# A change to a kernel

A Trainium2 kernel in raw Bass. Each change is traced through the code before it is run; then its result is given, and at the end why.

## The inputs

From the reference program:

~~~python
D_MODEL = 1024
BATCH = 1
SEQ = 512
DEPTH = 1
DEC_BATCH = 8
DEC_SEQ = 4
PAST_LEN = 2048
PAGE_SIZE = 128
SSD_HEADS = 8
SSD_HEAD_DIM = 64
SSD_INNER = SSD_HEADS * SSD_HEAD_DIM
SSD_GROUPS = 2
SSD_STATE = 128
SSD_CONV = 4
SSD_CHUNK = 128
CONV_DIM = SSD_INNER + 2 * SSD_GROUPS * SSD_STATE
ATT_HEADS = 8
ATT_HEAD_DIM = 64
ATT_INNER = ATT_HEADS * ATT_HEAD_DIM
IDX_HEADS = 8
IDX_DIM = 64
TOPK_MAX = 256
Q_BLOCK = 128
N_BUCKETS = 32
MAX_DISTANCE = 128
MEM_TOKENS = 256
MEM_HEADS = 4
MEM_HEAD_DIM = 128
MEM_INNER = MEM_HEADS * MEM_HEAD_DIM
PEER_HEADS = 8
PEER_KEYS = 128
PEER_EXPERTS = PEER_KEYS * PEER_KEYS
PEER_HALF = 128
PEER_QDIM = 2 * PEER_HALF
PEER_TOPK = 16
PEER_BLOCK = 128
MIX_WIDTH = SSD_INNER + ATT_INNER
IN_SPLITS = (SSD_INNER, CONV_DIM, SSD_HEADS, ATT_INNER, ATT_INNER, ATT_INNER, IDX_HEADS * IDX_DIM, IDX_DIM, IDX_HEADS)
IN_COLS = sum(IN_SPLITS)
ALPHA = (2.0 * DEPTH) ** 0.25
BETA = (8.0 * DEPTH) ** -0.25
LN_EPS = 1e-5
~~~

The reference program's inputs, by name, type and shape:

~~~text
x_prompt: float32 [1, 512, 1024]
mem_prompt: float32 [1, 256, 1024]
x_sample: float32 [8, 4, 1024]
cache_k: float32 [161, 128, 8, 64]
cache_v: float32 [161, 128, 8, 64]
cache_kidx: float32 [161, 128, 64]
cache_mem_k: float32 [8, 256, 4, 128]
cache_mem_v: float32 [8, 256, 4, 128]
state_ssm: float32 [8, 8, 64, 128]
state_conv: float32 [8, 3, 1024]
page_table: int32 [8, 16]
w_in: float32 [1024, 3664]
conv_w: float32 [4, 1024]
conv_b: float32 [1024]
dt_bias: float32 [8]
a_log: float32 [8]
d_skip: float32 [8]
ssd_norm_w: float32 [512]
rel_bias: float32 [32, 8]
w_out: float32 [1024, 1024]
ln1_g: float32 [1024]
ln1_b: float32 [1024]
w_cq: float32 [1024, 512]
w_ck: float32 [1024, 512]
w_cv: float32 [1024, 512]
w_co: float32 [512, 1024]
ln2_g: float32 [1024]
ln2_b: float32 [1024]
peer_wq: float32 [1024, 2048]
peer_subkeys: float32 [8, 2, 128, 128]
peer_u: float32 [16384, 1024]
peer_v: float32 [16384, 1024]
ln3_g: float32 [1024]
ln3_b: float32 [1024]
~~~

## The kernel

This version passes the check below. Parts that the changes do not touch are left out, as marked.

~~~python
from contextlib import ExitStack
import numpy as np
import concourse.bass as bass
from concourse import mybir
F32 = mybir.dt.float32
F32R = mybir.dt.float32r
I32 = mybir.dt.int32
U32 = mybir.dt.uint32
ALU = mybir.AluOpType
ACT = mybir.ActivationFunctionType
AX_X = mybir.AxisListType.X
P = 128
D = 1024
KD = D // P
SEQ, NB, TS = 512, 8, 4
NS = NB * TS
NT = SEQ + NS
HALF = NT // 2
NTILE = SEQ // P + 1
STILE = NTILE - 1
H, HD = 8, 64
CONV = 1024
NPAGE, PAGE = 16, 128
PAST = NPAGE * PAGE
NKEY = PAST + NS
NBUCKET = 32
MH, MD, MEM = 4, 128, 256
PH, NKEYS, TOPK = 8, 128, 16
ALPHA = 2.0 ** 0.25
EPS = 1e-5
NOT_SELECTED = -1e30
NOT_CAUSAL = -2e38
PICKED = -3e38
OFF_Z, OFF_XBC, OFF_DT, OFF_Q, OFF_K, OFF_V, OFF_QI, OFF_KI, OFF_WI = (
    0, 512, 1536, 1544, 2056, 2568, 3080, 3592, 3656)
B_XBC, B_Q, B_K, B_QI, B_KI, NBLK = 0, 8, 12, 16, 20, 21
S_DT, S_KI, S_WI, NSMALL = 0, 8, 72, 80
VEC = {}
_at = 0
for _name, _n in (("ssd_norm_w", 512), ("dt_bias", H), ("a_log", H), ("d_skip", H), ("bias_far", H)):
    VEC[_name] = (_at, _n)
    _at += _n
NVEC = _at
def rows(t):
    return P if t < STILE else NS
def cols(t):
    return slice(t * P, t * P + rows(t))
class Link:
    def __init__(self, eng, own):
        self.eng, self.own, self.count = eng, own, {}
    def count_up(self, ins, sem):
        self.count[id(sem)] = self.count.get(id(sem), 0) + 1
        ins.then_inc(sem, 1)
    def __call__(self, ins, sem=None):
        sem = self.own if sem is None else sem
        self.count_up(ins, sem)
        self.eng.wait_ge(sem, self.count[id(sem)])
class Ctx:
    def __init__(self, nc, A):
        self.nc, self.A = nc, A
        self.stack, self.sems = ExitStack(), []
        self.psum = self.stack.enter_context(nc.psum_tensor("psum", [P, 8, 512], F32))
        self.bank = [self.psum[:, i] for i in range(8)]
    def pair(self, i):
        return self.psum[:, 2 * i:2 * i + 2, 0:HALF]
    def keep(self, stack, name, shape, side="left"):
        return stack.enter_context(self.nc.sbuf_tensor(name, shape, F32, side=side))
    def sem(self, name, software_dma=False):
        s = self.nc.alloc_semaphore(name)
        if not software_dma:
            self.sems.append(s)
        return s
    def reset_semaphores(self):
        spans = []
        for num in sorted(s.num for s in self.sems):
            if spans and spans[-1][1] == num:
                spans[-1][1] = num + 1
            else:
                spans.append([num, num + 1])
        with self.nc.Block() as block:
            @block.gpsimd
            def _(pool):
                for lo, hi in spans:
                    pool.sem_clear(range(lo, hi))
        for s in self.sems:
            self.nc.release_semaphore(s)
        self.sems = []
def stage_project(c):
    nc, A, bank = c.nc, c.A, c.bank
    RING = 4
    with ExitStack() as es:
        def sb(name, shape, dt=F32):
            return es.enter_context(nc.sbuf_tensor(name, shape, dt))
        xT = sb("xT", [P, KD, NT])
        wblk = sb("wblk", [P, RING, KD, P])
        wrow = sb("wrow", [P, 2, KD, 512])
        wsmall = sb("wsmall", [P, KD, NSMALL])
        krow = sb("krow", [P, 2, NTILE, P])
        crow = sb("crow", [NS + 3, CONV])
        x_in, small_in, state_in = c.sem("x_in"), c.sem("wsmall_in"), c.sem("state_conv_in")
# ... lines 101 to 106 stand in the diff
        NROW = 3 * NTILE
        with nc.Block() as block:
            @block.sync
            def _(sp):
                sp.dma_start(xT[:], A["xT"]).then_inc(x_in, 16)
                for j in range(NBLK):
                    if j >= RING:
                        sp.wait_ge(blk_mm, j - RING + 1)
                    sp.dma_start(wblk[:, j % RING], A["w_blk"][j]).then_inc(blk_in[j % RING], 16)
                    if j == 2:
                        sp.dma_start(c.convin_s[:, :, :, 0:3], A["state_convT"]).then_inc(state_in, 16)
                for i in range(2):
                    sp.dma_start(wrow[:, i], A["w_row"][i]).then_inc(row_in[i], 16)
                sp.dma_start(wsmall[:], A["w_small"]).then_inc(small_in, 16)
                sp.wait_ge(state_in, 16)
            @block.tensor
            def _(pe):
                pe.wait_ge(x_in, 16)
                for j in range(NBLK):
# ... lines 126 to 150 stand in the diff
                        pe.wait_ge(row_in[i], 16)
                    else:
                        pe.wait_ge(small_in, 16)
# ... lines 154 to 160 stand in the diff
                        width = 512 if i < 2 else NSMALL
                        for k in range(KD):
                            last = nc.tensor.matmul(bank[n % 4][0:rows(t), 0:width], xT[:, k, cols(t)],
                                                    w[:, k, 0:width], start=k == 0, stop=k == KD - 1)
                        last.then_inc(row_mm, 1)
                        n += 1
            @block.scalar
# ... lines 168 to 185 stand in the diff
                        act.wait_ge(row_mm, n + 1)
                        dst = (c.z, c.v, c.small)[i]
                        nc.scalar.activation(dst[0:rows(t), t], bank[n % 4][0:rows(t), 0:dst.shape[2]],
                                             ACT.Copy).then_inc(row_ev, 1)
                        n += 1
# ... lines 191 to 223 stand in the diff
                pool.wait_ge(blk_dve, B_Q)
                pool.dma_start(A["conv_p"][0], crow[0:3, :]).then_inc(store, 16)
# ... lines 226 to 232 stand in the diff
                    pool.dma_start(A["k_s"][:, o:o + P], krow[0:NS, j % 2, STILE]).then_inc(kst[j % 2], 16)
                pool.wait_ge(row_ev, NROW)
                pool.dma_start(A["v_p"].rearrange("(t p) n -> p t n", p=P), c.v[:, 0:STILE]).then_inc(store, 16)
                pool.dma_start(A["v_s"], c.v[0:NS, STILE]).then_inc(store, 16)
                pool.dma_start(A["kidx_p"].rearrange("(t p) n -> p t n", p=P),
                               c.small[:, 0:STILE, S_KI:S_KI + HD]).then_inc(store, 16)
                pool.dma_start(A["kidx_s"], c.small[0:NS, STILE, S_KI:S_KI + HD]).then_inc(store, 16)
                pool.wait_ge(store, 16 * (1 + NB + 4))
                pool.wait_ge(kst[0], 64)
                pool.wait_ge(kst[1], 64)
def stage_ssd(c):
    nc, A, bank = c.nc, c.A, c.bank
    with ExitStack() as es:
        def sb(name, shape, dt=F32):
            return es.enter_context(nc.sbuf_tensor(name, shape, dt))
        convw, convb = sb("convw", [P, KD, 4]), sb("convb", [P, KD])
        acc = sb("conv_acc", [P, 2, NT])
        xbcT = sb("xbcT", [P, KD, NT])
        xsN, BN = sb("xsN", [P, 512]), sb("BN", [P, 256])
        dtN, aN = sb("dtN", [P, NTILE, H]), sb("aN", [P, NTILE, H])
        negA = sb("negA", [P, H])
        u, w1, w2 = sb("sp_u", [P, NTILE, H]), sb("sp_1", [P, NTILE, H]), sb("sp_2", [P, NTILE, H])
        aexp = sb("aexp", [P, H, P])
        seg, M = sb("seg", [P, H, P]), sb("Mdecay", [P, H, P])
        Sm = sb("Smask", [P, 2, P])
        acum, last_, dte, ea, edl = (sb(n, [P, H]) for n in ("acum", "alast", "dte", "ea", "edl"))
        xd, xdd, y, t1 = (sb(n, [P, 512]) for n in ("xd", "xdd", "yssd", "yt"))
        hT = sb("stateT", [P, 512])
        rms = sb("rms", [P, 4])
        CTm = sb("CTm", [P, 2, NB, NS])
        stT = sb("stT", [P, NB, 512])
        stN = sb("stN", [P, NB, 4, P])
        aexp64 = sb("aexp64", [NS, H, HD])
        xddm = sb("xddm", [NS, NB, 512])
        eD = sb("eD", [P, 4, NB])
        ssmo = sb("ssmo", [P, 4, P])
        conv_in, st_in = c.sem("ssd_in"), c.sem("state_in")
        conv_done, xbc_ready = c.sem("conv_done"), c.sem("xbc_ready")
        d_own, a_own = c.sem("ssd_dve"), c.sem("ssd_act")
        names = ("dt_pre", "dt_e", "tr_mm", "tr_ev", "a_ready", "cum_mm", "seg_pre", "decay", "ea_pre", "ea_done",
                 "m_ready", "y_mm", "y_done", "sz_done", "rms_pre", "rms_sqrt", "yn_ready", "ynT_mm", "ynT_ev",
                 "xdd_ready", "st_mm", "h_ready", "ho_mm", "ho_ev", "ns_mm", "ns_ev", "eD_mm", "eD_done", "ctm")
        s = {n: c.sem("ssd_" + n) for n in names}
        store = c.sem("ssd_store")
        vec = lambda name, n=P: c.vecs[0:n, VEC[name][0]:VEC[name][0] + VEC[name][1]]
        def by_head(ap, n, width=HD):
            return ap.unsqueeze(2).to_broadcast([n, H, width])
        with nc.Block() as block:
            @block.sync
            def _(sp):
                sp.dma_start(convw[:], A["conv_w"]).then_inc(conv_in, 16)
                sp.dma_start(convb[:], A["conv_b"]).then_inc(conv_in, 16)
                sp.dma_start(stT[:], A["state_ssmT"]).then_inc(st_in, 16)
                sp.dma_start(stN[:], A["state_ssm"]).then_inc(st_in, 16)
                sp.wait_ge(s["ho_ev"], 1)
                sp.dma_start(A["ssm_p"].rearrange("(k p) n -> p k n", p=P), ssmo[:]).then_inc(store, 16)
                sp.wait_ge(s["ns_ev"], NB)
                sp.dma_start(A["ssm_s"].rearrange("b (k p) n -> p b k n", p=P), stN[:]).then_inc(store, 16)
                sp.wait_ge(store, 32)
            @block.tensor
            def _(pe):
                pe.wait_ge(xbc_ready, 2 * KD)
                for t in range(NTILE):
                    n = rows(t)
                    sample = t == STILE
                    tri = c.tri if not sample else c.triS
                    if t:
                        pe.wait_ge(s["ynT_ev"], t)
                        pe.wait_ge(s["y_done"], t)
                        pe.wait_ge(s["h_ready"], t)
                    for k in range(6):
                        dst = bank[0][0:n, k * P:(k + 1) * P] if k < 4 else bank[1][0:n, (k - 4) * P:(k - 3) * P]
                        ins = nc.tensor.transpose(dst, xbcT[:, k, cols(t)], c.ident[:])
                    ins.then_inc(s["tr_mm"], 1)
                    pe.wait_ge(s["a_ready"], t + 1)
                    nc.tensor.matmul(bank[2][0:n, 0:H], tri[0:n, 0:n], aN[0:n, t], start=True, stop=True)
                    nc.tensor.matmul(bank[2][0:n, H:2 * H], c.ones[0:n, 0:n] if not sample else c.onesS[:],
                                     aN[0:n, t], start=True, stop=True)
                    for h in range(H):
                        nc.tensor.matmul(bank[3 + h // 4][0:n, (h % 4) * n:(h % 4 + 1) * n], aexp[0:n, h, 0:n],
                                         tri[0:n, 0:n], start=True, stop=True)
                    for g in range(2):
                        ins = nc.tensor.matmul(bank[5][0:n, g * n:(g + 1) * n], xbcT[:, 4 + g, cols(t)],
                                               xbcT[:, 6 + g, cols(t)], start=True, stop=True)
# ... lines 317 to 329 left out
                    elif t:
                        for g in range(2):
                            ins = nc.tensor.matmul(bank[7][0:n, g * 256:(g + 1) * 256], xbcT[:, 6 + g, cols(t)],
# ... lines 333 to 341 left out
                    for k in range(4):
                        ins = nc.tensor.transpose(bank[1][:, k * n:(k + 1) * n], y[0:n, k * P:(k + 1) * P],
                                                  c.ident[0:n, 0:n])
                    ins.then_inc(s["ynT_mm"], 1)
                pe.wait_ge(s["h_ready"], STILE)
                for k in range(4):
                    ins = nc.tensor.transpose(bank[3][:, k * P:(k + 1) * P], hT[:, k * P:(k + 1) * P], c.ident[:])
# ... lines 349 to 363 left out
            def _(act):
# ... lines 365 to 368 left out
                for k in range(KD):
# ... lines 370 to 372 left out
                    nc.scalar.activation(xbcT[:, k, SEQ:NT], acc[:, k % 2, SEQ:NT], ACT.Silu,
# ... lines 374 to 377 left out
                for t in range(NTILE):
# ... lines 379 to 387 left out
                    nc.scalar.activation(c.mixedT[:, 0:4, cols(t)],
                                         bank[1][:, 0:4 * n].rearrange("p (k n) -> p k n", k=4),
                                         ACT.Copy).then_inc(s["ynT_ev"], 1)
                act.wait_ge(s["ho_mm"], 1)
                nc.scalar.activation(ssmo[:], bank[3][:].rearrange("p (k n) -> p k n", k=4),
                                     ACT.Copy).then_inc(s["ho_ev"], 1)
# ... lines 394 to 397 left out
            def _(dve):
# ... lines 399 to 405 left out
                for t in range(NTILE):
                    n = rows(t)
                    link(V.tensor_scalar(w1[0:n, t], dtN[0:n, t], -1.0, None, ALU.mult))
                    link(V.tensor_tensor(w1[0:n, t], w1[0:n, t], dtN[0:n, t], ALU.min),
                         s["dt_pre"] if t == STILE else None)
# ... lines 411 to 427 left out
                for k in range(KD):
# ... lines 429 to 431 left out
                    as_ = acc[:, k % 2, SEQ:NT].rearrange("p (b t) -> p b t", b=NB)
                    for tap in range(4):
                        w = convw[:, k, tap:tap + 1]
                        sem = conv_done if tap == 3 else None
                        xp, xs = c.convin_p[:, k, tap:tap + SEQ], c.convin_s[:, k, :, tap:tap + TS]
# ... lines 437 to 443 left out
                for g in range(2):
                    link(V.tensor_tensor(CTm[:, g], xbcT[:, 6 + g, SEQ:NT].unsqueeze(1).to_broadcast([P, NB, NS]),
                                         c.bcol[:], ALU.mult), s["ctm"] if g else None)
                for t in range(NTILE):
                    n = rows(t)
                    sample = t == STILE
# ... lines 450 to 505 left out
                link(V.tensor_copy(aexp64[:], by_head(aN[0:NS, STILE], NS)))
# ... lines 507 to 516 left out
def stage_dsa_prompt(c):
    nc, A, bank = c.nc, c.A, c.bank
# ... lines 519 to 521 left out
    with ExitStack() as es:
# ... lines 523 to 544 left out
        with nc.Block() as block:
# ... lines 546 to 556 left out
            def _(pe):
# ... lines 558 to 565 left out
                def scores(t):
                    nk = (t + 1) * P
                    for h in range(H):
# ... lines 569 to 572 left out
                        nc.tensor.matmul(bank[h % 2][:, 0:nk], c.qiT[lo:lo + HD, h // 2, cols(t)],
                                         c.kiT[lo:lo + HD, 0:nk], start=True, stop=True).then_inc(s["idx_mm"], 1)
                def attend(t):
                    nk = (t + 1) * P
                    def tail(h):
# ... lines 578 to 581 left out
                        for k in range(t + 1):
                            ins = nc.tensor.transpose(bank[4 + h % 2][:, k * P:(k + 1) * P],
                                                      E[:, h % 2, k * P:(k + 1) * P], c.ident[:])
# ... lines 585 to 590 left out
                    for h in range(H):
# ... lines 592 to 595 left out
                        nc.tensor.matmul(bank[2 + h % 2][:, 0:nk], c.qT[lo:lo + HD, h // 2, cols(t)],
                                         c.kT[lo:lo + HD, h // 2, 0:nk], start=True, stop=True).then_inc(s["qk_mm"], 1)
# ... lines 598 to 605 left out
                    for k in range(4):
                        ins = nc.tensor.transpose(bank[7][:, k * P:(k + 1) * P], o[:, k * P:(k + 1) * P], c.ident[:])
# ... lines 608 to 614 left out
            def _(act):
# ... lines 616 to 624 left out
                def attend(t):
                    nk = (t + 1) * P
                    for h in range(H):
# ... lines 628 to 636 left out
                        nc.scalar.activation(PT[:, h % 2, 0:t + 1], bank[4 + h % 2][:, 0:nk].rearrange(
                            "p (k q) -> p k q", q=P), ACT.Copy).then_inc(s["pt"], 1)
                    act.wait_ge(s["attT_mm"], t + 1)
                    nc.scalar.activation(c.mixedT[:, 4:8, cols(t)], bank[7][:].rearrange("p (k q) -> p k q", k=4),
                                         ACT.Copy).then_inc(s["attT"], 1)
# ... lines 642 to 712 left out
def stage_dsa_sample(c):
    nc, A, bank = c.nc, c.A, c.bank
    HT = H * TS
    HB = NB // 2
    NKC = PAST // 512
    topk = min(256, (PAST + TS) // 4)
    UP = 512 // PAGE
    RING = 6
    with ExitStack() as es:
# ... lines 722 to 746 left out
        ring = sb("kvring", [P, RING, UP * 512])
# ... lines 748 to 755 left out
        kv_in = [c.sem(f"kv_in{i}") for i in range(RING)]
# ... lines 757 to 760 left out
        with nc.Block() as block:
            @block.sync
            def _(sp):
                for dst, src in ((relb, "rel_bias"), (oh, "bucket_past"), (ohn, "bucket_new"),
                                 (exp_rows, "expand_rows"), (hmask, "head_mask"), (omask, "out_mask"),
                                 (tsel, "t_sel"), (tsum, "t_sum"), (wmask, "w_mask")):
                    sp.dma_start(dst[:], A[src]).then_inc(s["c_in"], 16)
# ... lines 768 to 779 left out
                for g in range(2):
                    for src in (A["kT_pages"], A["v_pages"]):
                        for at in range(g * HB * NPAGE, (g + 1) * HB * NPAGE, UP):
                            if n >= RING:
                                sp.wait_ge(kv_used, n - RING + 1)
                            for j in range(UP):
                                page = sp.value_load(pt[0:1, at + j:at + j + 1], min_val=0,
                                                     max_val=src.shape[0] - 1)
                                sp.dma_start(ring[:, n % RING, j * 512:(j + 1) * 512],
                                             src[bass.ds(page, 1)].rearrange("a p n -> p (a n)")
                                             ).then_inc(kv_in[n % RING], 16)
                            n += 1
            @block.gpsimd
            def _(pool):
                pool.dma_start(odd[:], c.qiT[HD:P, :, SEQ:NT]).then_inc(s["odd_in"], 16)
                pool.wait_ge(s["odd_in"], 16)
            @block.scalar
            def _(act):
# ... lines 798 to 806 left out
                for q in range(NKC + 1):
                    w = 512 if q < NKC else NS
                    src = bank[q] if q < NKC else bank[7]
                    if q == 0:
                        act.wait_ge(s["sel_mm"], NB)
                    nc.scalar.activation(sc[:, q * 512:q * 512 + w], src[0:NS, 0:w], ACT.Copy
                                         ).then_inc(s["sc_ready"], 1)
                for g in range(2):
# ... lines 815 to 821 left out
                    for q in range(5):
# ... lines 823 to 825 left out
                        if q < 4:
                            nc.scalar.activation(PT[:, 4 * q:4 * q + 4],
                                                 bank[5 + q % 2][:].rearrange("p (k r) -> p k r", k=4),
                                                 ACT.Copy).then_inc(s["pt"], 1)
                        else:
                            nc.scalar.activation(PT[0:NS, NPAGE], bank[5 + q % 2][0:NS, 0:P], ACT.Copy
                                                 ).then_inc(s["pt"], 1)
                    act.wait_ge(s["ot_mm"], HB * (g + 1))
                    nc.scalar.activation(c.mixedT[:, 4:8, SEQ + HB * TS * g:SEQ + HB * TS * (g + 1)],
                                         bank[7][:, 128:128 + 4 * HB * TS].rearrange("p (k r) -> p k r", k=4),
                                         ACT.Copy).then_inc(s["ot"], 1)
            @block.tensor
            def _(pe):
# ... lines 839 to 843 left out
                for b in range(NB):
                    pe.wait_ge(s[f"ki_in{b % 2}"], 16 * NPAGE * (b // 2 + 1))
                    lhsT = qiS[:, b].rearrange("d h t -> d (h t)")
                    for q in range(NKC + 1):
# ... lines 848 to 850 left out
                        elif b:
                            pe.wait_ge(s["relu"], b * (NKC + 1))
                        w, rhs = (512, kiS[:, b % 2, q * 512:(q + 1) * 512]) if q < NKC else (
                            NS, c.kiT[0:HD, SEQ:NT])
# ... lines 855 to 862 left out
                for g in range(2):
# ... lines 864 to 877 left out
                    for b in range(HB):
                        for q in range(NKC):
                            n = unit(g, 0, b, q)
                            pe.wait_ge(kv_in[n % RING], 16 * UP * (n // RING + 1))
                            kk = ring[:, n % RING].rearrange("p (j k n) -> p k j n", j=UP, k=4)
# ... lines 883 to 886 left out
                        for k in range(4):
                            ins = nc.tensor.matmul(bank[NKC][:, 0:NS], Q[:, b, k], c.kT[:, k, SEQ:NT], start=False,
# ... lines 889 to 891 left out
                    for q in range(5):
                        if q >= 2:
                            pe.wait_ge(s["pt"], 5 * g + q - 1)
                        for k in range(4 * q, min(4 * q + 4, NPAGE + 1)):
                            m = P if k < NPAGE else NS
                            ins = nc.tensor.transpose(bank[5 + q % 2][0:m, (k % 4) * P:(k % 4 + 1) * P],
                                                      Pm[:, k * P:k * P + m], c.ident[:])
# ... lines 899 to 907 left out
                    for b in range(HB):
# ... lines 909 to 911 left out
                        for q in range(NKC):
                            n = unit(g, 1, b, q)
                            pe.wait_ge(kv_in[n % RING], 16 * UP * (n // RING + 1))
                            for j in range(UP):
                                ins = nc.tensor.matmul(bank[5 + b % 2][0:HT, :],
                                                       PT[:, q * UP + j, b * HT:(b + 1) * HT],
                                                       ring[:, n % RING, j * 512:(j + 1) * 512],
                                                       start=q == 0 and j == 0, stop=False)
                            ins.then_inc(kv_used, 1)
                        nc.tensor.matmul(bank[5 + b % 2][0:HT, :], PT[0:NS, NPAGE, b * HT:(b + 1) * HT],
                                         c.v[0:NS, STILE], start=False, stop=True).then_inc(s["pv_mm"], 1)
# ... lines 923 to 928 left out
            def _(dve):
# ... lines 930 to 934 left out
                for k in range(4):
                    link(V.tensor_copy(qi[:, 0, k], c.qiT[0:HD, k, SEQ:NT].rearrange("d (b t) -> d b t", b=NB)))
                    link(V.tensor_copy(qi[:, 1, k], odd[:, k].rearrange("d (b t) -> d b t", b=NB)),
                         s["q_ready"] if k == 3 else None)
                link(V.tensor_tensor(wx[:], c.small[0:NS, STILE, S_WI:S_WI + H].unsqueeze(2).to_broadcast([NS, H, TS]),
# ... lines 940 to 956 left out
                for g in range(2):
# ... lines 958 to 960 left out
                    for b in range(HB):
                        own = Q[:, b, :, b * HT:(b + 1) * HT].rearrange("p k (h t) -> p k h t", t=TS)
                        at = SEQ + (g * HB + b) * TS
                        for k in range(4):
                            link(V.tensor_tensor(own[:, k],
                                                 c.qT[:, k, at:at + TS].unsqueeze(1).to_broadcast([P, H, TS]),
# ... lines 967 to 994 left out
def stage_mix(c):
    nc, A, bank = c.nc, c.A, c.bank
    with ExitStack() as es:
# ... lines 998 to 1006 left out
        with nc.Block() as block:
            @block.sync
            def _(sp):
                sp.dma_start(w[:], A["w_out"]).then_inc(s["in"], 16)
                sp.dma_start(x[:, 0:STILE], A["x_rows"][0:SEQ].rearrange("(t p) n -> p t n", p=P)).then_inc(s["in"], 16)
                sp.dma_start(x[0:NS, STILE], A["x_rows"][SEQ:NT]).then_inc(s["in"], 16)
                sp.dma_start(gb[:], A["ln1"].to_broadcast([P, 2, D])).then_inc(s["in"], 16)
            @block.tensor
            def _(pe):
                pe.wait_ge(s["in"], 64)
                def trans(t):
# ... lines 1018 to 1021 left out
                    for k in range(KD):
                        ins = nc.tensor.transpose(bank[4 + k // 4][:, (k % 4) * n:(k % 4 + 1) * n],
                                                  c.h[0:n, t, k * P:(k + 1) * P], c.ident[0:n, 0:n])
                    ins.then_inc(s["tr_mm"], 1)
                for t in range(NTILE):
                    if t >= 2:
                        pe.wait_ge(s["res"], t - 1)
                    for q in range(2):
                        for k in range(KD):
                            ins = nc.tensor.matmul(bank[2 * (t % 2) + q][0:rows(t), :], c.mixedT[:, k, cols(t)],
# ... lines 1032 to 1035 left out
                trans(STILE)
            @block.scalar
            def _(act):
                for t in range(NTILE):
# ... lines 1040 to 1043 left out
                    nc.scalar.activation(c.hT[:, 0:4, cols(t)], bank[4][:, 0:4 * n].rearrange("p (k n) -> p k n", k=4),
                                         ACT.Copy)
                    nc.scalar.activation(c.hT[:, 4:8, cols(t)], bank[5][:, 0:4 * n].rearrange("p (k n) -> p k n", k=4),
                                         ACT.Copy).then_inc(s["tr"], 1)
# ... lines 1048 to 1062 left out
def stage_memory(c):
    nc, A, bank = c.nc, c.A, c.bank
    with ExitStack() as es:
# ... lines 1066 to 1073 left out
        q = sb("q_mem", [P, MH, NT])
# ... lines 1075 to 1088 left out
        with nc.Block() as block:
            @block.sync
            def _(sp):
                for dst, src in ((memT, "memT"), (wck, "w_ck"), (wcv, "w_cv"), (wcq, "w_cq"), (wco, "w_co")):
                    sp.dma_start(dst[:], A[src]).then_inc(s["in"], 16)
# ... lines 1094 to 1109 left out
            def _(pe):
# ... lines 1111 to 1122 left out
                for h in range(MH):
# ... lines 1124 to 1128 left out
                    for k in range(KD):
                        ins = nc.tensor.matmul(bank[2 + h % 2][:, 0:NS], wcq[:, k, h * P:(h + 1) * P],
                                               c.hT[:, k, SEQ:NT], start=k == 0, stop=k == KD - 1)
# ... lines 1132 to 1134 left out
                for t in range(NTILE):
                    n = rows(t)
                    sample = t == STILE
                    if not sample:
                        for h in range(MH):
                            ins = nc.tensor.matmul(bank[h // 2][:, (h % 2) * MEM:(h % 2 + 1) * MEM], q[:, h, cols(t)],
# ... lines 1141 to 1153 left out
                    for h in range(MH):
                        for m in range(2):
                            ins = nc.tensor.transpose(bank[2 + m][:, h * n:(h + 1) * n],
                                                      Pm[0:n, h, m * P:(m + 1) * P], c.ident[0:n, 0:n])
# ... lines 1158 to 1182 left out
                    for k in range(KD):
                        ins = nc.tensor.transpose(bank[(4, 7)[k // 4]][:, (k % 4) * n:(k % 4 + 1) * n],
                                                  c.h[0:n, t, k * P:(k + 1) * P], c.ident[0:n, 0:n])
# ... lines 1186 to 1188 left out
            def _(act):
                act.wait_ge(s["kv_mm"], 4 + MH)
                for h in range(MH):
                    nc.scalar.activation(mkT[:, h], bank[4 + h // 2][:, (h % 2) * MEM:(h % 2 + 1) * MEM],
                                         ACT.Copy).then_inc(s["kv_ev"], 1)
                for h in range(MH):
                    act.wait_ge(s["q_mm"], h + 1)
                    nc.scalar.activation(q[:, h, 0:SEQ], bank[h % 2][:], ACT.Copy)
                    nc.scalar.activation(q[:, h, SEQ:NT], bank[2 + h % 2][:, 0:NS], ACT.Copy).then_inc(s["q_ev"], 1)
                for t in range(NTILE):
                    n = rows(t)
                    act.wait_ge(s["max"], t + 1)
                    for h in range(MH):
                        src = bank[h // 2][:, (h % 2) * MEM:(h % 2 + 1) * MEM] if t < STILE else \
                            bank[h if h < 2 else h + 4][0:NS, 0:MEM]
                        nc.scalar.activation(Pm[0:n, h], src, ACT.Exp, bias=mx[0:n, h:h + 1], scale=SCALE,
                                             accum_out=den[0:n, h:h + 1]).then_inc(s["exp"], 1)
                    act.wait_ge(s["trp_mm"], t + 1)
                    for m in range(2):
                        nc.scalar.activation(PT[:, :, m, 0:n], bank[2 + m][:, 0:MH * n].rearrange(
                            "p (h n) -> p h n", h=MH), ACT.Copy).then_inc(s["pt"], 1)
                    act.wait_ge(s["o_mm"], t + 1)
                    nc.scalar.activation(oT[:, :, 0:n], bank[4][:, 0:MH * n].rearrange("p (h n) -> p h n", h=MH),
                                         ACT.Copy).then_inc(s["oT"], 1)
# ... lines 1213 to 1215 left out
                    nc.scalar.activation(c.hT[:, 0:4, cols(t)], bank[4][:, 0:4 * n].rearrange("p (k n) -> p k n", k=4),
                                         ACT.Copy)
                    nc.scalar.activation(c.hT[:, 4:8, cols(t)], bank[7][:, 0:4 * n].rearrange("p (k n) -> p k n", k=4),
                                         ACT.Copy).then_inc(s["tr"], 1)
            @block.vector
            def _(dve):
# ... lines 1222 to 1228 left out
                for h in range(MH):
                    link(V.tensor_tensor(qm[:, h], q[:, h, SEQ:NT].unsqueeze(1).to_broadcast([P, NB, NS]), c.bcol[:],
                                         ALU.mult), s["qm"] if h == MH - 1 else None)
                for t in range(NTILE):
                    n = rows(t)
                    dve.wait_ge(s["log_mm"], t + 1)
                    if t < STILE:
# ... lines 1236 to 1252 left out
def stage_route(c):
    nc, A, bank = c.nc, c.A, c.bank
    NJ = 2 * PH
    RING = 3
    with ExitStack() as es:
        def sb(name, shape, dt=F32):
            return es.enter_context(nc.sbuf_tensor(name, shape, dt))
        wq = sb("wq", [P, RING, KD, P])
        sk = sb("subkeys", [P, NJ, NKEYS])
        qp = sb("qp", [P, 2, NT])
        S = sb("S", [P, NTILE, NJ * NKEYS])
# ... lines 1264 to 1275 left out
        wq_in = [c.sem(f"wq_in{i}") for i in range(RING)]
# ... lines 1277 to 1280 left out
        with nc.Block() as block:
            @block.sync
            def _(sp):
                sp.dma_start(sk[:], A["subkeysT"]).then_inc(sk_in, 16)
                for j in range(NJ):
                    if j >= RING:
                        sp.wait_ge(q_mm, j - RING + 1)
                    sp.dma_start(wq[:, j % RING], A["wq_blk"][j]).then_inc(wq_in[j % RING], 16)
            @block.tensor
            def _(pe):
                pe.sem_inc(res_mm, 1)
                pe.wait_ge(sk_in, 16)
                def scores(j):
# ... lines 1294 to 1296 left out
                    for t in range(NTILE):
                        dst = bank[4 + j % 2][:, t * P:(t + 1) * P] if t < STILE else bank[6 + j % 2][0:NS, 0:P]
                        ins = nc.tensor.matmul(dst, qp[:, j % 2, cols(t)], sk[:, j], start=True, stop=True)
                    ins.then_inc(s_mm, 1)
                for j in range(NJ):
                    pe.wait_ge(wq_in[j % RING], 16 * (j // RING + 1))
                    if j >= 2:
                        pe.wait_ge(q_ev, j - 1)
                    for q in range(2):
                        for k in range(KD):
                            ins = nc.tensor.matmul(c.pair(j % 2)[:, q], wq[:, j % RING, k],
                                                   c.hT[:, k, q * HALF:(q + 1) * HALF],
# ... lines 1309 to 1313 left out
                for t in range(NTILE):
# ... lines 1315 to 1319 left out
                    for q in range(3):
                        ins = nc.tensor.transpose(bank[0][:, q * P:(q + 1) * P], res[:, q], c.ident[:])
                    ins.then_inc(res_mm, 1)
            @block.scalar
            def _(act):
                def scores(j):
# ... lines 1326 to 1328 left out
                    nc.scalar.activation(S[:, 0:STILE, j * NKEYS:(j + 1) * NKEYS],
                                         bank[4 + j % 2][:].rearrange("p (t n) -> p t n", t=STILE),
                                         ACT.Copy).then_inc(s_ev, 1)
                    nc.scalar.activation(S[0:NS, STILE, j * NKEYS:(j + 1) * NKEYS], bank[6 + j % 2][0:NS, 0:P],
                                         ACT.Copy).then_inc(s_ev, 1)
                for j in range(NJ):
# ... lines 1335 to 1337 left out
                    nc.scalar.activation(qp[:, j % 2].rearrange("p (c t) -> p c t", c=2), c.pair(j % 2),
                                         ACT.Copy).then_inc(q_ev, 1)
# ... lines 1340 to 1342 left out
                for t in range(NTILE):
# ... lines 1344 to 1347 left out
                    nc.scalar.activation(c.slots[:, :, cols(t)],
                                         bank[0][:, 0:3 * P].rearrange("p (q n) -> p q n", q=3)[:, :, 0:n],
                                         ACT.Copy).then_inc(res_ev, 1)
            @block.vector
            def _(dve):
                V = nc.vector
                V.memset(S[:, STILE], 0.0).then_inc(zero, 1)
# ... lines 1355 to 1397 left out
GS = 4
NG = NKEYS // GS
TB = 64
NTB = SEQ // TB
GCOL = GS * NT
U_START = 2
def stage_gates(c):
    nc, A, bank = c.nc, c.A, c.bank
    with ExitStack() as es:
# ... lines 1407 to 1422 left out
        with nc.Block() as block:
# ... lines 1424 to 1456 left out
            def _(act):
                act.sem_inc(g_ev, 2)
                def body(tok, n, at, b, u):
                    act.wait_ge(g_mm, n + 3)
                    nc.scalar.activation(G[:, b % 2, :, bass.ds(at, 4)].rearrange("p j t -> p t j"),
                                         bank[u][:].rearrange("p (t j) -> p t j", t=4), ACT.Copy).then_inc(g_ev, 1)
# ... lines 1463 to 1466 left out
            def _(sp):
                first = 0
                for b, (tok0, count) in enumerate(blocks):
# ... lines 1470 to 1472 left out
                    dst = A["gates"][:, :, b * GS * TB:b * GS * TB + GS * w]
                    if b < NTB:
                        sp.dma_start(dst.rearrange("g p n -> p g n"),
                                     G[:, b % 2].rearrange("p (g j) t -> p g (j t)", j=GS)).then_inc(stored[b % 2], 16)
                    else:
                        for j in range(GS):
                            sp.dma_start(dst[:, :, j * NS:(j + 1) * NS].rearrange("g p t -> p g t"),
# ... lines 1480 to 1483 left out
def stage_experts(c):
    nc, A, bank = c.nc, c.A, c.bank
    with ExitStack() as es:
        def sb(name, shape, dt=F32):
            return es.enter_context(nc.sbuf_tensor(name, shape, dt))
        hH, hL = sb("hH", [P, KD, NT], F32R), sb("hL", [P, KD, NT], F32R)
# ... lines 1490 to 1492 left out
        a, wf = sb("acts", [P, 2, NT]), sb("wf", [P, NT])
        wH, wL = sb("wH", [P, GS, NT], F32R), sb("wL", [P, GS, NT], F32R)
# ... lines 1495 to 1509 left out
        with nc.Block() as block:
            @block.sync
            def _(sp):
                def body(g, p, last):
                    for j in range(GS):
                        n = g * GS + j
                        sp.wait_ge(u_split, n + 1)
                        src = A["uT"][bass.ds(n, 1)] if not isinstance(n, int) else A["uT"][n:n + 1]
                        sp.dma_start(u[:, j % 2], src.rearrange("a p k n -> p (a k) n")).then_inc(u_in[j % 2], 16)
                loop(sp, body)
            @block.gpsimd
            def _(pool):
                for g in range(2):
                    pool.dma_start(G[:, g], A["gates"][g]).then_inc(G_in[g], 16)
                def body(g, p, last):
                    for j in range(GS):
                        n = g * GS + j
                        pool.wait_ge(v_split, n + 1)
                        src = A["v_rows"][bass.ds(n, 1)] if not isinstance(n, int) else A["v_rows"][n:n + 1]
                        pool.dma_start(v[:, j % 2], src.rearrange("a p n -> p (a n)")).then_inc(v_in[j % 2], 16)
                    if not last:
# ... lines 1531 to 1535 left out
            def _(act):
                act.sem_inc(u_act, R)
                def high_u(n, j):
                    act.wait_ge(u_in[j % 2], (n - j % 2) * 8 + 16)
                    act.wait_ge(u_mm, n + 1)
                    nc.scalar.activation(uH[:, j % 2], u[:, j % 2], ACT.Copy).then_inc(u_hi, 1)
                high_u(0, 0)
                def body(g, p, last):
                    for j in range(GS):
                        n = g * GS + j
                        if not (last and p == 1 and j == GS - 1):
# ... lines 1547 to 1549 left out
                        nc.scalar.activation(vH[:, j], v[:, j % 2], ACT.Copy).then_inc(v_hi, 1)
                        act.wait_ge(u_mm, n + 1 + R)
                        act.wait_ge(w_done, n + 1)
                        nc.scalar.activation(a[:, j % 2].rearrange("p (c t) -> p c t", c=2), c.pair(j % 2),
# ... lines 1554 to 1556 left out
            def _(dve):
# ... lines 1558 to 1573 left out
                def body(g, p, last):
# ... lines 1575 to 1577 left out
                    for j in range(GS):
                        n = g * GS + j
                        if not (last and p == 1 and j == GS - 1):
# ... lines 1581 to 1591 left out
                        own(V.tensor_tensor(wf[:, SEQ:NT], a[:, j % 2, SEQ:NT],
# ... lines 1593 to 1596 left out
                    for k in range(KD):
                        dve.wait_ge(v_mm, g * KD + k + 2)
                        yk = y[:, k].rearrange("p (c t) -> p c t", c=2)
                        V.tensor_tensor(yk, yk, c.pair(2 + k % 2), ALU.add).then_inc(y_added, 1)
# ... lines 1601 to 1603 left out
            def _(pe):
# ... lines 1605 to 1607 left out
                def body(g, p, last):
                    for j in range(GS):
# ... lines 1610 to 1612 left out
                        for q in range(2):
                            dst, cs = c.pair(j % 2)[:, q], slice(q * HALF, (q + 1) * HALF)
                            parts = [(w, x, k) for k in range(KD) for w, x in ((uH, hH), (uH, hL), (uL, hH))]
                            for m, (w, x, k) in enumerate(parts):
                                ins = nc.tensor.matmul(dst, w[:, j % 2, k], x[:, k, cs], start=m == 0,
                                                       stop=m == len(parts) - 1)
                        ins.then_inc(u_mm, 1)
                    for k in range(KD):
                        pe.wait_ge(y_added, g * KD + k + 1)
                        for q in range(2):
                            dst, cs = c.pair(2 + k % 2)[:, q], slice(q * HALF, (q + 1) * HALF)
                            parts = [(w, x, j) for j in range(GS) for w, x in ((vH, wH), (vH, wL), (vL, wH))]
                            for m, (w, x, j) in enumerate(parts):
# ... lines 1626 to 1628 left out
                                ins = nc.tensor.matmul(dst, w[:, j, k * P:(k + 1) * P], x[:, j, cs], start=m == 0,
# ... lines 1630 to 1632 left out
def stage_finish(c):
    nc, A, bank = c.nc, c.A, c.bank
    with ExitStack() as es:
# ... lines 1636 to 1643 left out
        with nc.Block() as block:
            @block.tensor
            def _(pe):
                for t in range(NTILE):
# ... lines 1648 to 1650 left out
                    for k in range(KD):
                        ins = nc.tensor.transpose(bank[2 * (t % 2) + k // 4][0:n, (k % 4) * P:(k % 4 + 1) * P],
                                                  c.hT[:, k, cols(t)], c.ident[:])
# ... lines 1654 to 1674 left out
            def _(sp):
                sp.dma_start(gb[:], A["ln3"].to_broadcast([P, 2, D])).then_inc(s["gb"], 16)
                for t in range(NTILE):
                    sp.wait_ge(s["out"], t + 1)
                    dst = A["y_p"][t * P:(t + 1) * P] if t < STILE else A["y_s"]
                    sp.dma_start(dst, out[0:rows(t), t]).then_inc(s["store"], 16)
# ... lines 1681 to 1692 left out
def build(nc, A, upto=99, dump=None):
    c = Ctx(nc, A)
    with c.stack, ExitStack() as right:
        c.ident = c.keep(c.stack, "ident", [P, P])
# ... lines 1697 to 1708 left out
        c.const = {"ident": c.ident, "iota": c.iota, "tri": c.tri, "low": c.low, "lowneg": c.lowneg, "ones": c.ones, "triS": c.triS, "lowS": c.lowS, "lowSneg": c.lowSneg, "onesS": c.onesS, "bsel": c.bsel, "bcol": c.bcol}
        stage_constants(c)
        with ExitStack() as mid:
            c.mixedT = c.keep(mid, "mixedT", [P, KD, NT])
            with ExitStack() as att:
                c.qT = c.keep(att, "qT", [P, 4, NT])
                c.kT = c.keep(att, "kT", [P, 4, NT])
                c.qiT = c.keep(att, "qiT", [P, 4, NT])
                c.kiT = c.keep(att, "kiT", [P, NT])
                c.v = c.keep(att, "v", [P, NTILE, 512])
                c.small = c.keep(att, "small", [P, NTILE, NSMALL])
                with ExitStack() as ssd:
                    c.convin_p = c.keep(ssd, "convin_p", [P, KD, SEQ + 3])
                    c.convin_s = c.keep(ssd, "convin_s", [P, KD, NB, TS + 3])
# ... lines 1723 to 1734 left out
            c.hT = c.keep(right, "hT", [P, KD, NT], "right")
# ... lines 1736 to 1741 left out
        with ExitStack() as routed:
            c.slots = c.keep(routed, "slots", [P, 3, NT], "right")
# ... lines 1744 to 1790 left out
def layouts(x):
# ... lines 1792 to 1801 left out
    out = {
        "xT": chunks(c(xr.T)),
        "x_rows": xr,
        "w_blk": c(chunks(wt).reshape(P, KD, NBLK, P).transpose(2, 0, 1, 3)),
# ... lines 1806 to 1844 left out
def kernel(**inputs):
# ... lines 1846 to 1854 left out
    A["gates"] = nc.dram_tensor("gate_table", [NG, P, GCOL], F32, kind="Internal").ap()
# ... lines 1856 to 1858 left out
~~~

## The check

Each version is built for the chip and then run in the instruction-level simulator with its race detector on. The run must end, and the outputs must be finite and agree with the reference within bounds. A version can fail by a data race, a semaphore race, a deadlock, NaN or inf, wrong values, a read of memory that it has not written, or a refusal by the build. The simulator fills memory that was never written with NaN and refuses most reads of bytes that still belong to an earlier tile. The race detector takes semaphore waits and drains, with what follows from them, as order. Queue order serves between TensorE's matmuls and transposes, except in the row-tile case below; on another engine it does not order a compute instruction's write after an earlier compute instruction's read, whatever the distance. It also counts as data races, when nothing orders them, two engines on one PSUM bank and 32-partition quadrant, reads included; two matmuls from different row tiles of one tiling mode into one bank and quadrant; and two Pool instructions in which different Q7 cores both read or both write the same 16 partitions, the cores being counted from each operand's start partition. A wait on an engine's compute instruction covers its earlier compute instructions. Most reads of SBUF or PSUM bytes last written under another tensor's name are refused, padding included.

## Change 1, to the kernel above

~~~diff
--- before.py
+++ after.py
@@ -101,6 +101,7 @@
         blk_in = [c.sem(f"wblk_in{i}") for i in range(RING)]
         row_in = [c.sem(f"wrow_in{i}") for i in range(2)]
         blk_mm, blk_act, blk_dve = c.sem("blk_mm"), c.sem("blk_act"), c.sem("blk_dve")
+        k_mm, k_ev = c.sem("krow_mm"), c.sem("krow_ev")
         row_mm, row_ev = c.sem("row_mm"), c.sem("row_ev")
         pad_done, store = c.sem("pad_done"), c.sem("proj_store", True)
         kst = [c.sem(f"krow_store{i}", True) for i in range(2)]
@@ -126,25 +127,25 @@
                     pe.wait_ge(blk_in[j % RING], 16 * (j // RING + 1))
                     if j >= 2:
                         pe.wait_ge(blk_act, j - 1)
-                        pe.wait_ge(blk_dve, j - 1)
-                    big, little, tall = bank[j % 2], bank[2 + j % 2], bank[4 + j % 2]
-                    for k in range(KD):
-                        nc.tensor.matmul(big[:], wblk[:, j % RING, k], xT[:, k, 0:SEQ],
-                                         start=k == 0, stop=k == KD - 1)
-                    for k in range(KD):
-                        last = nc.tensor.matmul(little[:, 0:NS], wblk[:, j % RING, k], xT[:, k, SEQ:NT],
-                                                start=k == 0, stop=k == KD - 1)
+                        pe.wait_ge(blk_dve, min(j - 1, B_Q))
+                    for q in range(2):
+                        for k in range(KD):
+                            last = nc.tensor.matmul(c.pair(j % 2)[:, q], wblk[:, j % RING, k],
+                                                    xT[:, k, q * HALF:(q + 1) * HALF],
+                                                    start=k == 0, stop=k == KD - 1)
                     if j < B_Q:
                         for k in range(KD):
-                            last = nc.tensor.matmul(tall[0:NS + 3, 0:P], xT[:, k, SEQ - 3:NT],
+                            last = nc.tensor.matmul(bank[4 + j % 2][0:NS + 3, 0:P], xT[:, k, SEQ - 3:NT],
                                                     wblk[:, j % RING, k], start=k == 0, stop=k == KD - 1)
-                    if B_K <= j < B_QI:
+                    last.then_inc(blk_mm, 1)
+                    if B_K < j <= B_QI:
+                        pe.wait_ge(blk_act, j)
+                        if j >= B_K + 3:
+                            pe.wait_ge(k_ev, j - B_K - 2)
                         for t in range(NTILE):
-                            dst = tall[:, t * P:(t + 1) * P] if t < STILE else bank[6 + j % 2][0:NS, 0:P]
-                            for k in range(KD):
-                                last = nc.tensor.matmul(dst, xT[:, k, cols(t)], wblk[:, j % RING, k],
-                                                        start=k == 0, stop=k == KD - 1)
-                    last.then_inc(blk_mm, 1)
+                            dst = bank[4 + j % 2][:, t * P:(t + 1) * P] if t < STILE else bank[6 + j % 2][0:NS, 0:P]
+                            last = nc.tensor.transpose(dst, c.kT[:, j - 1 - B_K, cols(t)], c.ident[:])
+                        last.then_inc(k_mm, 1)
                 n = 0
                 for i in range(3):
                     if i < 2:
@@ -154,7 +155,6 @@
                     for t in range(NTILE):
                         if n < 2:
                             pe.wait_ge(blk_act, NBLK)
-                            pe.wait_ge(blk_dve, NBLK)
                         if n >= 4:
                             pe.wait_ge(row_ev, n - 3)
                         w = wrow[:, i] if i < 2 else wsmall
@@ -168,18 +168,21 @@
             def _(act):
                 for j in range(NBLK):
                     act.wait_ge(blk_mm, j + 1)
-                    big = bank[j % 2]
                     if j < B_Q:
-                        dst = c.convin_p[:, j, 3:3 + SEQ]
-                    elif j < B_K:
-                        dst = c.qT[:, j - B_Q, 0:SEQ]
+                        nc.scalar.activation(c.convin_p[:, j, 3:3 + HALF], c.pair(j % 2)[:, 0], ACT.Copy)
+                        nc.scalar.activation(c.convin_p[:, j, 3 + HALF:3 + SEQ], c.pair(j % 2)[:, 1, 0:SEQ - HALF],
+                                             ACT.Copy).then_inc(blk_act, 1)
+                        continue
+                    if j < B_K:
+                        dst = c.qT[:, j - B_Q]
                     elif j < B_QI:
-                        dst = c.kT[:, j - B_K, 0:SEQ]
+                        dst = c.kT[:, j - B_K]
                     elif j < B_KI:
-                        dst = c.qiT[:, j - B_QI, 0:SEQ]
+                        dst = c.qiT[:, j - B_QI]
                     else:
-                        dst = c.kiT[:, 0:SEQ]
-                    nc.scalar.activation(dst, big[:], ACT.Copy).then_inc(blk_act, 1)
+                        dst = c.kiT[:]
+                    nc.scalar.activation(dst.rearrange("p (c t) -> p c t", c=2), c.pair(j % 2),
+                                         ACT.Copy).then_inc(blk_act, 1)
                 n = 0
                 for i in range(3):
                     for t in range(NTILE):
@@ -191,33 +194,22 @@
             @block.vector
             def _(dve):
                 nc.vector.memset(c.convin_p[:, :, 0:3], 0.0).then_inc(pad_done, 1)
-                for j in range(NBLK):
+                for j in range(B_Q):
                     dve.wait_ge(blk_mm, j + 1)
-                    little, tall = bank[2 + j % 2], bank[4 + j % 2]
-                    if j < B_Q:
+                    if j == 0:
                         dve.wait_ge(state_in, 16)
-                        dst = c.convin_s[:, j, :, 3:3 + TS]
-                    elif j < B_K:
-                        dst = c.qT[:, j - B_Q, SEQ:NT]
-                    elif j < B_QI:
-                        dst = c.kT[:, j - B_K, SEQ:NT]
-                    elif j < B_KI:
-                        dst = c.qiT[:, j - B_QI, SEQ:NT]
-                    else:
-                        dst = c.kiT[:, SEQ:NT]
-                    src = little[:, 0:NS]
-                    if j < B_Q:
-                        src = src.rearrange("p (b t) -> p b t", b=NB)
-                    last = nc.vector.tensor_copy(dst, src)
-                    if j < B_Q:
-                        last = nc.vector.tensor_copy(crow[:, j * P:(j + 1) * P], tall[0:NS + 3, 0:P])
-                    if B_K <= j < B_QI:
-                        if j >= B_K + 2:
-                            dve.wait_ge(kst[j % 2], 32)
-                        nc.vector.tensor_copy(krow[:, j % 2, 0:STILE],
-                                              tall[:].rearrange("p (t n) -> p t n", t=STILE))
-                        last = nc.vector.tensor_copy(krow[0:NS, j % 2, STILE], bank[6 + j % 2][0:NS, 0:P])
-                    last.then_inc(blk_dve, 1)
+                    nc.vector.tensor_copy(c.convin_s[:, j, :, 3:3 + TS],
+                                          c.pair(j % 2)[:, 1, SEQ - HALF:HALF].rearrange("p (b t) -> p b t", b=NB))
+                    nc.vector.tensor_copy(crow[:, j * P:(j + 1) * P],
+                                          bank[4 + j % 2][0:NS + 3, 0:P]).then_inc(blk_dve, 1)
+                for i in range(4):
+                    dve.wait_ge(k_mm, i + 1)
+                    if i >= 2:
+                        dve.wait_ge(kst[i % 2], 32)
+                    nc.vector.tensor_copy(krow[:, i % 2, 0:STILE],
+                                          bank[4 + (i + 1) % 2][:].rearrange("p (t n) -> p t n", t=STILE))
+                    nc.vector.tensor_copy(krow[0:NS, i % 2, STILE],
+                                          bank[6 + (i + 1) % 2][0:NS, 0:P]).then_inc(k_ev, 1)
                 dve.wait_ge(pad_done, 1)
             @block.gpsimd
             def _(pool):
@@ -226,7 +218,7 @@
                 for b in range(NB):
                     pool.dma_start(A["conv_s"][b], crow[3 + TS * b + 1:3 + TS * (b + 1), :]).then_inc(store, 16)
                 for j in range(B_K, B_QI):
-                    pool.wait_ge(blk_dve, j + 1)
+                    pool.wait_ge(k_ev, j - B_K + 1)
                     o = (j - B_K) * P
                     pool.dma_start(A["k_p"].rearrange("(t p) n -> p t n", p=P)[:, :, o:o + P],
                                    krow[:, j % 2, 0:STILE]).then_inc(kst[j % 2], 16)
~~~

### Trace

1. Hunks in order.
- Hunk 1: adds semaphores `k_mm`, `k_ev`.
- Hunk 2 (PE): the projection goes to `c.pair(j % 2)[:, q]` (banks 2·(j%2)+q, columns 0:272) in place of `big`/`little`. The `blk_dve` wait is capped at `B_Q`. The row-major K matmuls become transposes of `c.kT` into banks 4..7, one block later, counted by `k_mm`. `blk_mm` is incremented before them.
- Hunk 3 (PE): the wait `blk_dve >= NBLK` before the row matmuls is removed.
- Hunk 4 (ACT): evacuates `c.pair(j % 2)`. For j < 8 it makes two copies into `convin_p`; otherwise one copy of all NT columns into `qT`, `kT`, `qiT`, `kiT`.
- Hunk 5 (DVE): the loop runs only to `B_Q`, reads `c.pair(j % 2)[:, 1, 240:272]` and banks 4/5; a new loop of 4 copies banks 4..7 to `krow`, incrementing `k_ev`.
- Hunk 6 (Pool): the K stores wait on `k_ev` instead of `blk_dve`.

2. Constants and shapes. NT = 544, HALF = 272, SEQ − HALF = 240. `pair(i)` is `psum[:, 2i:2i+2, 0:272]`, so pair 0 is banks 0,1 and pair 1 is banks 2,3. Each matmul writes 272 fp32 columns inside one bank, below 512. Each `q` group starts with `start=k == 0` in its own bank, so no two groups share a bank.
ACT for j < 8: `convin_p[:, j, 3:275]` from bank q=0 (272 columns, tokens 0..271), and `convin_p[:, j, 275:515]` from q=1 columns 0:240 (tokens 272..511). DVE takes q=1 columns 240:272, tokens 512..543, 32 columns as 8×4. The tokens are covered exactly once. For j ≥ 8 the destination `[P, 544]` viewed as `[P, 2, 272]` matches the pair.

3. Who reads the banks of a pair for j < 8? Before the change ACT read `bank[j % 2]` and DVE read `bank[2 + j % 2]` and `bank[4 + j % 2]`: always different banks. After it:
- ACT: `act.wait_ge(blk_mm, j + 1)`, then reads `c.pair(j % 2)[:, 0]`, then `c.pair(j % 2)[:, 1, 0:SEQ - HALF]`.
- DVE: `dve.wait_ge(blk_mm, j + 1)`, at j = 0 also `state_in >= 16`, then reads `c.pair(j % 2)[:, 1, SEQ - HALF:HALF]`.
Trip j = 0: both read bank 1, all 128 partitions, ACT columns 0:240 and DVE columns 240:272. Trip j = 1: both read bank 3. Trip j = 7: both read bank 3.
Is there an order between the two reads? The ACT loop waits only on `blk_mm`. The DVE loop waits on `blk_mm` and `state_in`. `blk_mm` reaching j+1 follows from PE waits `blk_act >= j − 1` and `blk_dve >= min(j − 1, 8)`, which cover blocks up to j−2 only, and nothing at j = 0 or 1. `state_in` comes from a DMA on SP that follows no ACT work; the first `blk_mm` wait on SP is at j = 4, after that DMA is issued. Neither engine waits on `blk_act` or `blk_dve` of block j. Both loops are printed in full in the diff.
The Trainium skill, page "PSUM — Partial Sum Buffer", states that two different engines on one bank and 32-partition quadrant collide, read against read included, and also when the columns are disjoint. The check counts this as a data race. The two accesses to bank 1 at j = 0 are unordered on every schedule.

4. PE overwrite of the pairs. At j = 2 PE waits `blk_act >= 1`, `blk_dve >= 1` before banks 0,1; `blk_act` sits on the second ACT copy, which covers the first, and `blk_dve` on the second DVE copy. At j = 9 the wait is min(8, 8) = 8, covering DVE's block 7. From j = 10 the wait stays at 8, the final count of the shortened loop, so it is satisfiable. Reuse of banks 0..3, and of banks 4/5 for j < 8, is ordered by those two waits.

5. The transposes, j = 13..16. At j = 13: `pe.wait_ge(blk_act, 13)` covers ACT's blocks 0..12, so `kT[:, 0]` (block 12) is written over all 544 columns before it is read. Destination banks 5 and 7; DVE trip i = 0 reads `bank[4 + 1]` and `bank[6 + 1]` after `k_mm >= 1`. At j = 14: `kT[:, 1]`, banks 4 and 6, i = 1 reads 4 and 6. At j = 15: `k_ev >= 15 − 12 − 2 = 1`, DVE trip 0 has left banks 5 and 7. At j = 16: `k_ev >= 2`, `kT[:, 3]`, banks 4 and 6. Earlier DVE reads of banks 4/5 are covered by `blk_dve >= 8`. Shapes: input `[128, 128]` to `[128, 128]`; the sample tile `[128, 32]` to `[32, 128]` with `ident[:]`, the form of `transpose(dst, xbcT[:, k, cols(t)], c.ident[:])`; operands are fp32 in SBUF and the output is PSUM. Transposes do not accumulate, so four in one bank leave each other's data. The values equal the former row matmuls.

6. The earlier `blk_mm` increment. SP refills slot `j % 4` after `blk_mm >= j − 3`. The transposes read no `wblk`, so the last reader of the slot still carries the increment. ACT block j does not wait on the transposes, so PE's wait `blk_act >= j` closes no cycle.

7. `krow` and the stores. Pool j = 12..15 waits `k_ev >= 1..4` and reads slot `j % 2` = 0,1,0,1, equal to `i % 2`. Each trip adds 32 to `kst[j % 2]`. DVE trips 2 and 3 wait `kst >= 32`, when only the first two DMAs of that slot have been issued; the next two need `k_ev` from the same DVE trip. Final waits are 64 each: two trips × 32. Pool first waits `blk_dve >= 8`, which DVE reaches before its `krow` loop, so no cycle forms.

8. The removed wait `blk_dve >= NBLK`. The row matmuls write `bank[n % 4]`, banks 0..3. DVE's last read of those banks is block 7, covered at j = 9. ACT's last read is covered by `blk_act >= 21`, which is the count of 21 increments. DVE's late reads of banks 4 to 7 do not meet the row matmuls; Pool's waits on `k_ev` and `kst` end them within the stage. The removal leaves nothing uncovered.

9. Writers for later stages. The sample columns of `qT`, `kT`, `qiT`, `kiT` were written by DVE and are now written by ACT under the same names, over 0:544. No SBUF tensor grows; two semaphores are added.

10. Weighing. Counts, shapes and values agree, and no wait is unsatisfiable. The one fault is in step 3: ACT and DVE both read bank 1 (then bank 3) after the same `blk_mm` count with no wait between them, from the first trip of `stage_project` on. It is present on every schedule and precedes every other changed access. The forecast is a data race by PSUM bank conflict.

Verdict before the run: it fails with a data race (chance of passing: 4 in 100).

### Result

The version failed with a data race.

~~~text
PsumBankConflict: PSUM bank conflict (core 0): DVE READ(psum) and the earlier Activation READ(psum) both use PSUM bank 1, partitions 0-31, and nothing orders them: the earlier instruction is Activation instruction #2 and engine DVE is only synchronized with Activation instructions through #0.
Prior Instruction I-753 : ACT Activation out=[dt.float32@convin_p_set+275:[[4120, 128], [1, 240]]] in=[dt.float32@psum_set+512:[[4096, 128], [1, 240]], 0, 1, 0] func=ActivationFunctionType.Copy  update:S[blk_act]++1
Current Instruction I-836 : DVE TensorCopy wait:S[state_conv_in]>=16 out=[dt.float32@convin_s_set+3:[[448, 128], [7, 8], [1, 4]]] in=[dt.float32@psum_set+752:[[4096, 128], [1, 32]]] 
~~~

## Trying a fix

Step 3 found this fault. I-753 is ACT's second `convin_p` copy at j = 0, reading bank 1, columns 0:240; I-836 is DVE's `convin_s` copy, element 752 = 512 + 240. DVE needs a wait on `blk_act`, whose increment sits on I-753, in every trip.

~~~diff
--- before.py
+++ after.py
@@ -197,4 +197,5 @@
                 for j in range(B_Q):
                     dve.wait_ge(blk_mm, j + 1)
+                    dve.wait_ge(blk_act, j + 1)
                     if j == 0:
                         dve.wait_ge(state_in, 16)
~~~

`blk_act >= j + 1` puts DVE's read of bank 1 or 3 after both ACT copies of block j. ACT returns to that pair at block j + 2, whose matmuls follow `blk_dve >= j + 1`, so the other direction holds too. ACT waits only on `blk_mm` here, so no cycle forms and no count changes. The remaining risk is a fault among the transposes or the `krow` stores that the first stop hid; their counts recount correctly. Chance of passing: 91 in 100.

The patched version passed the check.

The run confirms that DVE's wait on `blk_act >= j + 1` orders both engines on banks 1 and 3, and that the transposes and `krow` stores pass in the simulator; the patched version was not run on a chip. The patch cures the fault and keeps the change. It gives up DVE's overlap with ACT's copies of the same block. The `crow` copy, from bank 4 or 5, is held back too, though it needs no such wait.

## Why change 1 failed

The deciding rule is in the Trainium skill, page "PSUM — Partial Sum Buffer": two engines on one bank and 32-partition quadrant collide, read against read and disjoint columns included. In its block loops the original kernel kept the two apart by bank: ACT on `bank[j % 2]`, DVE on banks 2 to 7.

By that page, such reads that overlap in time on a chip end the run with status 1004 and mostly return wrong data, near the edge of the overlap even without the error. In the failing version no wait prevents the overlap.

The trace in hindsight. Step 3 decided it, by listing the bank that each engine reads in each trip.

Step 10 is false in "precedes every other changed access": PE's 16 matmuls into `c.pair(0)` and ACT's copy of bank 0 come before it.

Step 5's "Transposes do not accumulate" rested on unprinted builder flags, since the PSUM page states this outright for 1- and 2-byte transposes and these are fp32. The patched version keeps those transposes and the PE and Pool waits of steps 4 to 8, and it passed, which settles them for the simulator only.

To carry over. When a change packs the outputs that ScalarE and VectorE evacuate into shared PSUM banks, list the bank and quadrant that each engine reads per trip. Disjoint columns of one bank in the same 32-partition quadrant still need an order between the two engines, or a single reader.
